# A change to a kernel

A Trainium2 kernel in Tile for eight cores. Each change is traced through the code before it is run; then its result is given, and at the end why.

## The inputs

From the reference program:

~~~python
D_MODEL = 1024
BATCH = 1
SEQ = 512
DEPTH = 1
CHUNK = 64
LEFT_CHUNKS = 8
BAND = (LEFT_CHUNKS + 1) * CHUNK
HEAD_DIM = 64
N_HEADS_A = 8
N_HEADS_B = 8
WIDTH_A = N_HEADS_A * HEAD_DIM
WIDTH_B = N_HEADS_B * HEAD_DIM
MIX_WIDTH = WIDTH_A + WIDTH_B
REL_CLIP = 128
N_REL = 2 * REL_CLIP + 1
SB_BLOCK = 128
MEM_LEN = 256
N_HEADS_MEM = 4
HEAD_DIM_MEM = D_MODEL // N_HEADS_MEM
N_EXPERTS = 32
TOP_K = 4
D_FF = D_MODEL
SWIGLU_LIMIT = 7.0
SWIGLU_ALPHA = 1.702
MOE_BLOCK = 128
LN_EPS = 1e-5
RMS_EPS = 1e-6
DEEPNORM_ALPHA = (2.0 * DEPTH) ** 0.25
DEEPNORM_BETA = (8.0 * DEPTH) ** -0.25
NEG_INF = -1e30
kernel_name = "hybrid_chunked_stickbreaking_memxattn_moe"
_drawn_inputs = setup_float32
def setup_float32(seed: int = 0) -> dict:
    key = jax.random.key(0)
    ks = jax.random.split(key, 20)
    def normal(k, shape, scale):
        return jax.random.normal(k, shape, jnp.float32) * scale
    beta = DEEPNORM_BETA
    x = normal(ks[0], (BATCH, SEQ, D_MODEL), 1.0)
    mem = normal(ks[1], (BATCH, MEM_LEN, D_MODEL), 1.0)
    col_scale = jnp.concatenate([
        jnp.ones((2 * WIDTH_A,), jnp.float32), jnp.full((WIDTH_A,), beta, jnp.float32),
        jnp.ones((2 * WIDTH_B,), jnp.float32), jnp.full((WIDTH_B,), beta, jnp.float32)])
    w_in = normal(ks[2], (DEPTH, D_MODEL, 3 * MIX_WIDTH), D_MODEL ** -0.5) * col_scale
    rel_bias = normal(ks[3], (DEPTH, N_HEADS_A, N_REL), 0.1)
    g_group_a = 1.0 + normal(ks[4], (DEPTH, WIDTH_A), 0.01)
    g_group_b = 1.0 + normal(ks[5], (DEPTH, WIDTH_B), 0.01)
    w_out = normal(ks[6], (DEPTH, MIX_WIDTH, D_MODEL), MIX_WIDTH ** -0.5 * beta)
    w_q_mem = normal(ks[7], (DEPTH, D_MODEL, D_MODEL), D_MODEL ** -0.5)
    kv_scale = jnp.concatenate([jnp.ones((D_MODEL,), jnp.float32), jnp.full((D_MODEL,), beta, jnp.float32)])
    w_kv_mem = normal(ks[8], (DEPTH, D_MODEL, 2 * D_MODEL), D_MODEL ** -0.5) * kv_scale
    w_o_mem = normal(ks[9], (DEPTH, D_MODEL, D_MODEL), D_MODEL ** -0.5 * beta)
    w_router = normal(ks[10], (DEPTH, D_MODEL, N_EXPERTS), D_MODEL ** -0.5)
    b_router = normal(ks[11], (DEPTH, N_EXPERTS), 0.01)
    w_gate_up = normal(ks[12], (DEPTH, N_EXPERTS, D_MODEL, 2 * D_FF), D_MODEL ** -0.5)
    b_gate_up = normal(ks[13], (DEPTH, N_EXPERTS, 2 * D_FF), 0.01)
    w_down = normal(ks[14], (DEPTH, N_EXPERTS, D_FF, D_MODEL), D_FF ** -0.5 * beta)
    b_down = normal(ks[15], (DEPTH, N_EXPERTS, D_MODEL), 0.01)
    ln_g = 1.0 + normal(ks[16], (DEPTH, 3, D_MODEL), 0.01)
    ln_b = normal(ks[17], (DEPTH, 3, D_MODEL), 0.01)
    return {"x": x, "mem": mem, "w_in": w_in, "rel_bias": rel_bias, "g_group_a": g_group_a,
            "g_group_b": g_group_b, "w_out": w_out, "w_q_mem": w_q_mem, "w_kv_mem": w_kv_mem,
            "w_o_mem": w_o_mem, "w_router": w_router, "b_router": b_router, "w_gate_up": w_gate_up,
            "b_gate_up": b_gate_up, "w_down": w_down, "b_down": b_down, "ln_g": ln_g, "ln_b": ln_b}
def setup_float32(seed=0):
    import zlib
    import numpy as np
    out = dict(_drawn_inputs(seed))
    spreads = {}
    factors = {'g_group_a': 7.757, 'g_group_b': 5.345, 'b_router': 3.312, 'b_gate_up': 8.0, 'b_down': 8.0}
    for name, (base, spread) in spreads.items():
        noise = np.random.default_rng([zlib.crc32(name.encode()), seed]).standard_normal(out[name].shape)
        drawn = base * np.exp(spread * noise) if base else spread * noise
        out[name] = jnp.asarray(drawn.astype(out[name].dtype))
    for name, factor in factors.items():
        out[name] = (out[name] * factor).astype(out[name].dtype)
    return out
def setup_inputs():
    return {k: jnp.asarray(v).astype(jnp.bfloat16) for k, v in setup_float32(0).items()}
~~~

## The kernel

This version passes the check below. Parts that the changes do not touch are left out, as marked.

~~~python
import concourse.bass as bass
import concourse.tile as tile
from concourse import mybir
from concourse.dve_ops import TENSOR_MUL_SAT
BF = mybir.dt.bfloat16
F32 = mybir.dt.float32
I32 = mybir.dt.int32
ACTF = mybir.ActivationFunctionType
ALU = mybir.AluOpType
AX = mybir.AxisListType
ENG = mybir.EngineType
GROUPS = [list(range(8))]
ALPHA = 2.0 ** 0.25
NEG = -1e30
def input_shard_spec():
    return {
        "mem": (None, "hbm", None),
        "w_q_mem": (None, None, ("core_a", "core_b")),
        "w_o_mem": (None, ("core_a", "core_b"), None),
        "rel_bias": (None, ("core_a", "core_b", "hbm"), None),
        "w_gate_up": (None, ("core_a", "core_b", "hbm"), None, None),
        "b_gate_up": (None, ("core_a", "core_b", "hbm"), None),
        "w_down": (None, ("core_a", "core_b", "hbm"), None, None),
        "b_down": (None, ("core_a", "core_b", "hbm"), None),
    }
def kernel(tc, ins, outs):
# ... lines 27 to 29 left out
    P = 128
# ... lines 31 to 36 left out
    def ps(shape, dt=F32, name="ps"):
        return psum.tile(shape, dt, name=name, tag="ps")
# ... lines 39 to 44 left out
    def cst(shape, dt, name):
        return const.tile(shape, dt, name=name)
    top.enter_context(tc.manual_schedule(engines={ENG.PE, ENG.DVE, ENG.Activation, ENG.SP}))
    wz = cst([P, 512], BF, "wz")
    nc.vector.memset(wz[:], 0.0)
    def warm(n):
        pw = ps([P, 512], name="pw")
        for _ in range(n):
            nc.tensor.matmul(pw[:], lhsT=wz[:, 0:P], rhs=wz[:], start=True, stop=True)
# ... lines 54 to 63 left out
    x_sb = ap_.tile([P, 4, 1024], BF, name="x_sb")
# ... lines 65 to 67 left out
    wi = ap_.tile([P, 8, 3, 2, 64], BF, name="wi")
    wv = ins["w_in"][0].rearrange("(ko p) (g c) -> p ko g c", p=P, g=6)
    def load_wi(*gs):
        for g in gs:
            nc.sync.dma_start(out=wi[:, :, g % 3, g // 3, :], in_=wv[:, :, g, bass.ds(pid * 64, 64)])
    load_wi(0, 3)
    mem_sb = ap_.tile([P, 1024], BF, name="mem_sb")
    wkv = wring.tile([P, 8, 512], BF, name="wkv", tag="wp")
    wqo = wring.tile([P, 8, 512], BF, name="wqo", tag="wp")
# ... lines 77 to 79 left out
    lng = cst([P, 2, 512], BF, "lng")
    lnb = cst([P, 2, 512], BF, "lnb")
# ... lines 82 to 86 left out
    v_dram = nc.dram_tensor("v_scratch", [640], BF)
    vline = ap_.tile([1, 640], BF, name="vline")
    strip = ap_.tile([P, 512], BF, name="strip")
# ... lines 90 to 123 left out
    qaz = ap_.tile([P, 512], BF, name="qaz")
    qbz = ap_.tile([P, 512], BF, name="qbz")
# ... lines 126 to 156 left out
    iota1 = cst([P, 512], F32, "iota1")
    sel = cst([P, 2, 32], BF, "sel")
    thr = cst([P, 3, 4], F32, "thr")
    bonus = cst([P, 4], F32, "bonus")
    def late_constants():
        nc.gpsimd.iota(iota1[:], [[1, 512]], base=1, channel_multiplier=0, allow_small_or_imprecise_dtypes=True)
        nc.gpsimd.memset(sel[:], 0.0)
        for i in range(3):
            nc.gpsimd.memset(thr[:, i, :], 128.0 * (i + 1))
        for e in range(4):
            nc.gpsimd.memset(bonus[:, e:e + 1], 3.0 - e + (0 if e else 16384.0))
        for jj in range(2):
            sj = sel[:, jj, jj * 16:(jj + 1) * 16]
            for r in range(8):
                nc.gpsimd.affine_select(out=sj, in_=sj, pattern=[[-1, 16]], compare_op=ALU.not_equal, fill=1.0, base=-16 * r, channel_multiplier=1)
    pieces = {}
    order = []
    flying = []
    throttle = [True]
    def stream(dst, src):
        if throttle and len(flying) >= 3:
            nc.values_load_multi_w_load_instructions(flying.pop(0), engines=[ENG.SP], skip_runtime_bounds_check_because="only waits for the load")
        nc.sync.dma_start(out=dst, in_=src)
        flying.append(dst[0:1, 0, 0:2].bitcast(I32))
    wo_v = ins["w_out"][0]
    for h in range(2):
        cs = slice(h * 512, (h + 1) * 512)
        t = wring.tile([P, 8, 512], BF, name="wp", tag="wp")
# ... lines 185 to 198 left out
    def load_next(n):
        for _ in range(n):
            if not queue:
                return
            key = queue.pop(0)
            kind, h = key[0], key[-1]
            e = order[key[1] - 1] if key[1] else 0
            src = ins["w_down" if kind == "d" else "w_gate_up"][0][bass.ds(e, 1)].rearrange("o k c -> (o k) c")
            c0 = h * 512 + (1024 if kind == "u" else 0)
            v = src.rearrange("(k p) c -> p k c", p=P)
            t = wring.tile([P, 8, 512], BF, name="wp", tag="wp")
            pieces[key] = t
            for g in range(2):
                stream(t[:, g * 4:(g + 1) * 4, :], v[:, g * 4:(g + 1) * 4, c0:c0 + 512])
    def hold(ap):
        nc.values_load_multi_w_load_instructions(ap, engines=[ENG.SP], skip_runtime_bounds_check_because="only waits for the data")
    def wcols(k, g):
        return wi[:, k, g].rearrange("p a e -> p (a e)")
    xT = ap_.tile([P, 8, 512], BF, name="xT")
# ... lines 218 to 225 left out
    kab = ap_.tile([P, 512], BF, name="kab")
# ... lines 227 to 235 left out
    nc.scalar.copy(out=kab[:, 256:512], in_=pk[:, 256:512])
    W = [512 - b * P for b in range(4)]
    zs, t1s, t2s, t3s, sps, wts = {}, {}, {}, {}, {}, {}
    ss, nms, pes, sms, pns = {}, {}, {}, {}, {}
    def z_scores(b):
        n = W[b]
        z = zs[b] = ps([P, 512], name="z")
        nc.tensor.matmul(z[:, 0:n], lhsT=kab[:, b * P:(b + 1) * P], rhs=qbz[:, b * P:512], start=True, stop=False)
        nc.tensor.matmul(z[:, 0:P], lhsT=ident[:], rhs=maskb[:], start=False, stop=True)
    def z_min(b):
        t1s[b] = ap_.tile([P, 512], F32, name=f"t1_{b}")
        nc.vector.tensor_scalar(out=t1s[b][:, 0:W[b]], in0=zs[b][:, 0:W[b]], scalar1=40.0, scalar2=None, op0=ALU.min)
    def z_exp(b):
        t2s[b] = t1s[b]
        nc.scalar.activation(out=t2s[b][:, 0:W[b]], in_=t1s[b][:, 0:W[b]], func=ACTF.Exp)
    def z_ln(b):
        t3s[b] = t1s[b]
        nc.scalar.activation(out=t3s[b][:, 0:W[b]], in_=t2s[b][:, 0:W[b]], func=ACTF.Ln, bias=c_one[:])
    def z_sp(b):
        n = W[b]
        sps[b] = ap_.tile([P, 512], BF, name=f"sp{b}")
        nc.vector.tensor_tensor(out=sps[b][:, 0:n], in0=t3s[b][:, 0:n], in1=zs[b][:, 0:n], op=ALU.max)
    def z_sum(b):
        n = W[b]
        for b2 in range(b, -1, -1):
            nc.tensor.matmul(zs[b2][:, W[b2] - n:W[b2]], lhsT=(ltri if b2 == b else nones)[:], rhs=sps[b][:, 0:n], start=False, stop=(b == 3), skip_group_check=True)
    def z_weights(b):
        n = W[b]
        wts[b] = ap_.tile([P, 512], BF, name=f"wt{b}")
        nc.scalar.activation(out=wts[b][:, 0:n], in_=zs[b][:, 0:n], func=ACTF.Exp)
    def a_scores(i):
        n = (i + 1) * P
        s = ss[i] = ps([P, 512], name="s")
        nc.tensor.matmul(s[:, 0:n], lhsT=qaz[:, i * P:(i + 1) * P], rhs=kab[:, 0:n], start=True, stop=False)
        nc.tensor.matmul(s[:, 0:n], lhsT=anti[:], rhs=strip[:, 512 - n:512], start=False, stop=True)
    def a_max(i):
        n = (i + 1) * P
        nms[i] = aw.tile([P, 1], F32, name="nm")
        nc.vector.reduce_max(out=nms[i][:], in_=ss[i][:, 0:n], axis=AX.X, negate=True)
    def a_exp(i):
        n = (i + 1) * P
        pes[i] = aw.tile([P, 512], BF, name="pe")
        sms[i] = aw.tile([P, 1], F32, name="sm")
        nc.scalar.activation(out=pes[i][:, 0:n], in_=ss[i][:, 0:n], func=ACTF.Exp, bias=nms[i][:], accum_out=sms[i][:])
    def a_norm(i):
        n = (i + 1) * P
        ri = aw.tile([P, 1], F32, name="ri")
        nc.vector.reciprocal(out=ri[:], in_=sms[i][:])
        pns[i] = aw.tile([P, 512], BF, name="pn")
        nc.vector.tensor_scalar(out=pns[i][:, 0:n], in0=pes[i][:, 0:n], scalar1=ri[:], scalar2=None, op0=ALU.mult)
    tps, pTs = {}, {}
    def a_turn(i):
        tps[i] = ps([P, 4, P], BF, name="tp")
        for b in range(i + 1):
            nc.tensor.transpose(tps[i][:, b, :], pns[i][:, b * P:(b + 1) * P], ident[:])
    def a_copy(i):
        pTs[i] = aw.tile([P, 4, P], BF, name="pT")
        nc.vector.tensor_copy(out=pTs[i][:, 0:i + 1, :], in_=tps[i][:, 0:i + 1, :])
    def a_out(i):
        for b in range(i + 1):
            nc.tensor.matmul(po[0:64, i * P:(i + 1) * P], lhsT=v_sb[:, b, 0:64], rhs=pTs[i][:, b, :], start=(b == 0), stop=(b == i))
    def b_out(b):
        nc.tensor.matmul(po[64:128, b * P:512], lhsT=v_sb[:, b, 64:128], rhs=wts[b][:, 0:W[b]], start=(b == 0), stop=(b == 3))
    memT = kvp.tile([P, 8, P], BF, name="memT")
    kvT = kvp.tile([P, 4, P], BF, name="kvT")
    wqT = kvp.tile([P, 2, 8, P], BF, name="wqT")
    mn = kvp.tile([P, 2048], BF, name="mn")
    mps = {}
    def mem_turn():
        mps["t"] = ps([P, 8, P], BF)
        for k in range(8):
            nc.tensor.transpose(mps["t"][:, k, :], mem_sb[:, k * P:(k + 1) * P], ident[:])
    def wq_turn(e):
        mps["q", e] = ps([P, 8, P], BF)
        for k in range(8):
            nc.tensor.transpose(mps["q", e][:, k, :], wq[:, k, e * P:(e + 1) * P], ident[:])
    def mem_kv(i):
        if i == 0:
            mps["kv"] = ps([P, 4, P])
        for k in range(8):
            nc.tensor.matmul(mps["kv"][:, i, :], lhsT=wkv[:, k, i * P:(i + 1) * P], rhs=memT[:, k, :], start=(k == 0), stop=(k == 7))
    def mem_m(h):
        mps["m", h] = ps([P, 4, P])
        for k in range(4):
            for e in range(2):
                nc.tensor.matmul(mps["m", h][:, k, :], lhsT=wqT[:, e, h * 4 + k, :], rhs=kvT[:, e, :], start=(e == 0), stop=(e == 1))
    def mem_n(h):
        mps["n", h] = ps([P, 512])
        for e in range(2):
            nc.tensor.matmul(mps["n", h][:], lhsT=kvT[:, 2 + e, :], rhs=wo[:, e, h * 512:(h + 1) * 512], start=(e == 0), stop=(e == 1))
# ... lines 326 to 330 left out
    v_sb = ap_.tile([P, 4, P], BF, name="v_sb")
# ... lines 332 to 348 left out
    nc.scalar.copy(out=v_sb[:], in_=pv[:])
    nc.scalar.copy(out=memT[:], in_=mps["t"][:])
# ... lines 351 to 375 left out
    a_exp(1)
    nc.vector.tensor_copy(out=wqT[:, 1], in_=mps["q", 1][:])
    a_out(3)
    mem_kv(1)
# ... lines 380 to 388 left out
    a_exp(0)
    nc.scalar.copy(out=kvT[:], in_=mps["kv"][:])
    a_turn(1)
    a_out(2)
# ... lines 393 to 398 left out
    oT = kvp.tile([P, 8, 64], F32, name="oT")
# ... lines 400 to 402 left out
    for h in range(2):
        mem_n(h)
    for h, eng in enumerate((nc.scalar.mul, nc.vector.tensor_scalar)):
        o, i = mn[:, h * 512:(h + 1) * 512], mps["m", h][:].rearrange("p k c -> p (k c)")
        if h:
            nc.vector.tensor_scalar(out=o, in0=i, scalar1=1.0 / 16, scalar2=None, op0=ALU.mult)
        else:
            nc.scalar.mul(o, i, 1.0 / 16)
    nc.scalar.copy(out=mn[:, 1024:1536], in_=mps["n", 0][:])
    nc.vector.tensor_copy(out=mn[:, 1536:2048], in_=mps["n", 1][:])
    orx = kvp.tile([P, 8, 64], F32, name="orx")
    MN = [wring.tile([P, 8, 512], BF, name="mnx", tag="wp") for _ in range(4)]
    cs1 = ExitStack()
    cc1 = cs1.enter_context(tc.collective(replica_groups=GROUPS, shared_outs=[orx[:]] + [t[:] for t in MN], sems=3))
    inc_o = cc1.remote_dma_broadcast_einops(orx[:], oT[:], remote_sem=cc1.sems[1], rearrange="R p S f -> S p R f")
    inc_mn = []
    for g in range(2):
        inc_mn.append(sum(cc1.remote_dma_broadcast_einops(MN[i][:], mn[:, i * 512:(i + 1) * 512], remote_sem=cc1.sems[2 * g], repeat="R p f -> S p R f") for i in (2 * g, 2 * g + 1)))
    load_next(1)
    for i in range(4):
        hold(mn[0:1, i * 512:i * 512 + 2].bitcast(I32))
    load_next(4)
    late_constants()
    gT = cst([P, 8], F32, "gT")
    meta = cst([P, 4, 32], F32, "meta")
    bguf, bdnf, pos1, g4f = meta[:, :, 0:16], meta[:, :, 16:24], meta[:, :, 24:28], meta[:, :, 28:32]
    pms_ = ps([P, P], BF)
    nc.tensor.transpose(pms_[:, 0:96], mrow[:], ident[0:96, 0:96])
    nc.tensor.transpose(pms_[:, 96:104], grow[:], ident[0:8, 0:8])
    bgv = pms_[:, 0:64].rearrange("p (e f) -> p e f", e=4)
    nc.vector.tensor_copy(out=gT[:], in_=pms_[:, 96:104])
    nc.vector.tensor_copy(out=bdnf, in_=pms_[:, 64:96].rearrange("p (e f) -> p e f", e=4))
    nc.vector.tensor_copy(out=meta[:, :, 0:8], in_=bgv[:, :, 0:8])
    nc.vector.tensor_scalar(out=meta[:, :, 8:16], in0=bgv[:, :, 8:16], scalar1=7.0, scalar2=None, op0=ALU.add)
    wr_f = cst([P, 8, 32], F32, "wr_f")
    nc.gpsimd.tensor_copy(out=wr_f[:], in_=wr_b[:])
    att.close()
    row = ExitStack()
    rp = row.enter_context(tc.sbuf_pool(name="row", bufs=1))
    rw = row.enter_context(tc.sbuf_pool(name="roww", bufs=2))
    def residual(terms):
        acc = [ps([P, 256], name="acc") for _ in range(2)]
        for c in range(2):
            for i, (m, res) in enumerate(terms):
                nc.tensor.matmul(acc[c][:], lhsT=m[:], rhs=res[:, c * 256:(c + 1) * 256], start=(i == 0), stop=False, skip_group_check=True)
        return acc
    def rows_mm(acc, lhs, name):
        for k in range(8):
            for c in range(2):
                for h in range(2):
                    nc.tensor.matmul(acc[c][h * 64:(h + 1) * 64, :], lhsT=lhs(k), rhs=pieces[(name, h)][:, k, c * 256:(c + 1) * 256], start=False, stop=(k == 7), skip_group_check=True)
    cc1.wait_inc(cc1.sems[1], inc_o, acquire=[orx[:]])
    sq = rp.tile([P, 8, 64], BF, name="sq")
    nc.scalar.activation(out=sq[:, 0:4, :], in_=orx[:, 0:4, :], func=ACTF.Square)
    nc.vector.tensor_tensor(out=sq[:, 4:8, :], in0=orx[:, 4:8, :], in1=orx[:, 4:8, :], op=ALU.mult)
    og = rp.tile([P, 8, 64], F32, name="og")
    nc.vector.tensor_tensor(out=og[:], in0=orx[:], in1=gT[:].unsqueeze(2).broadcast_to([P, 8, 64]), op=ALU.mult)
    pms = ps([P, 64])
    for h in range(8):
        nc.tensor.matmul(pms[:], lhsT=bones[:], rhs=sq[:, h, :], start=(h == 0), stop=(h == 7))
    acc1 = residual([(alpha_hi, xres), (alpha_lo, xres)])
    rstd = rp.tile([P, 64], F32, name="rstd")
    lnr = rp.tile([P, 64], F32, name="lnr")
    nc.scalar.activation(out=lnr[:], in_=pms[:], func=ACTF.Ln, bias=c_rms[:])
    nc.scalar.activation(out=rstd[:], in_=lnr[:], func=ACTF.Exp, scale=-0.5)
    on = rp.tile([P, 8, 64], BF, name="on")
    nc.vector.tensor_tensor(out=on[:], in0=og[:], in1=rstd[:].unsqueeze(1).broadcast_to([P, 8, 64]), op=ALU.mult)
    def layer_norm(acc, l, outs_):
        st = rw.tile([P, 2, 2], F32, name="st")
        rsq = rw.tile([P, 2, 256], BF, name="rsq")
        for c in range(2):
            nc.scalar.activation(out=rsq[:, c], in_=acc[c][:], func=ACTF.Square, accum_out=st[:, c, 1:2])
            nc.vector.reduce_sum(out=st[:, 1 - c, 0:1], in_=acc[1 - c][:], axis=AX.X)
        pm = ps([P, 2])
        for c in range(2):
            nc.tensor.matmul(pm[:], lhsT=pairm[:], rhs=st[:, c, :], start=(c == 0), stop=(c == 1))
        warm(8)
        m2 = rw.tile([P, 2], F32, name="m2")
        nc.vector.tensor_copy(out=m2[:], in_=pm[:])
        nv = rw.tile([P, 1], F32, name="nv")
        nc.vector.tensor_scalar(out=nv[:], in0=m2[:, 0:1], scalar1=m2[:, 0:1], scalar2=1e-5, op0=ALU.mult, op1=ALU.subtract)
        rs = rw.tile([P, 1], F32, name="rs")
        ls = rw.tile([P, 1], F32, name="ls")
        nc.scalar.activation(out=ls[:], in_=nv[:], func=ACTF.Ln, scale=-1.0, bias=m2[:, 1:2])
        nc.scalar.activation(out=rs[:], in_=ls[:], func=ACTF.Exp, scale=-0.5)
        t = rw.tile([P, 512], F32, name="t")
        for c in range(2):
            cs = slice(c * 256, (c + 1) * 256)
            nc.vector.scalar_tensor_tensor(out=t[:, cs], in0=acc[c][:], scalar=m2[:, 0:1], in1=lng[:, l, cs], op0=ALU.subtract, op1=ALU.mult)
        for o in outs_:
            nc.vector.scalar_tensor_tensor(out=o, in0=t[:], scalar=rs[:], in1=lnb[:, l, :], op0=ALU.mult, op1=ALU.add)
    warm(4)
    for g in range(2):
        cc1.wait_inc(cc1.sems[2 * g], inc_mn[g], acquire=[t[:] for t in MN[2 * g:2 * g + 2]])
    cs1.close()
    rows_mm(acc1, lambda k: on[:, k, :], "wout")
    warm(5)
    x1 = rp.tile([P, 512], F32, name="x1")
    x1b = rp.tile([P, 512], BF, name="x1b")
    layer_norm(acc1, 0, [x1b[:], x1[:]])
    pt = ps([P, 4, P], BF)
    for k in range(4):
        nc.tensor.transpose(pt[:, k, :], x1b[:, k * P:(k + 1) * P], ident[:])
    x1T = rp.tile([P, 4, 2, 64], BF, name="x1T")
    nc.vector.tensor_copy(out=x1T[:].rearrange("p k h t -> p k (h t)"), in_=pt[:])
    pss = [ps([P, 256], name="pss") for _ in range(2)]
    for hl in range(2):
        for k in range(8):
            for hh in range(2):
                c = hh * 4 + hl * 2
                nc.tensor.matmul(pss[hl][hh * 64:(hh + 1) * 64, :], lhsT=x1T[:, k % 4, k // 4, :], rhs=MN[k // 4][:, c:c + 2, (k % 4) * P:(k % 4 + 1) * P], start=(k == 0), stop=(k == 7))
    acc2 = residual([(identa, x1)])
    nm2 = rp.tile([P, 2], F32, name="nm2")
    pme = rp.tile([P, 2, 256], BF, name="pme")
    sm2 = rp.tile([P, 2], F32, name="sm2")
    ri2 = rp.tile([P, 2], F32, name="ri2")
    pmn = rp.tile([P, 2, 256], BF, name="pmn")
    for hl in range(2):
        nc.vector.reduce_max(out=nm2[:, hl:hl + 1], in_=pss[hl][:], axis=AX.X, negate=True)
    for hl in range(2):
        nc.scalar.activation(out=pme[:, hl, :], in_=pss[hl][:], func=ACTF.Exp, bias=nm2[:, hl:hl + 1], accum_out=sm2[:, hl:hl + 1])
        nc.vector.reciprocal(out=ri2[:, hl:hl + 1], in_=sm2[:, hl:hl + 1])
        nc.vector.tensor_scalar(out=pmn[:, hl, :], in0=pme[:, hl, :], scalar1=ri2[:, hl:hl + 1], scalar2=None, op0=ALU.mult)
    ptm = ps([P, 4, P], BF)
    for c in range(4):
        nc.tensor.transpose(ptm[:, c, :], pmn[:, c // 2, (c % 2) * P:(c % 2 + 1) * P], ident[:])
    pmT = rp.tile([P, 4, P], BF, name="pmT")
    nc.vector.tensor_copy(out=pmT[:], in_=ptm[:])
    warm(3)
    for h in range(2):
        pieces[("vwo", h)] = MN[2 + h]
    rows_mm(acc2, lambda k: pmT[:, k % 4, k // 4 * 64:(k // 4 + 1) * 64], "vwo")
    warm(5)
    x2 = keep.tile([P, 512], F32, name="x2")
    msg = keep.tile([P, 512], BF, name="msg")
    gmsg = keep.tile([64, 32], BF, name="gmsg")
    layer_norm(acc2, 1, [x2[:], msg[:]])
    ev0 = keep.tile([P, 4, 512], BF, name="ev0")
    ev1 = keep.tile([P, 4, 512], BF, name="ev1")
    evg = keep.tile([P, 4, 32], BF, name="evg")
    ptx = [ps([P, 2, P], F32, name="ptx") for _ in range(2)]
    for k in range(4):
        nc.tensor.transpose(ptx[k // 2][:, k % 2, :], x2[:, k * P:(k + 1) * P], identf[:])
    x2T = rp.tile([P, 4, 2, 64], F32, name="x2T")
    nc.vector.tensor_copy(out=x2T[:, 0:2].rearrange("p k h t -> p k (h t)"), in_=ptx[0][:])
    nc.scalar.copy(out=x2T[:, 2:4].rearrange("p k h t -> p k (h t)"), in_=ptx[1][:])
    plg = ps([64, 32])
    for c in range(8):
        nc.tensor.matmul(plg[:], lhsT=x2T[:, c % 4, c // 4, :], rhs=wr_f[:, c, :], start=(c == 0), stop=(c == 7))
    lg = rp.tile([64, 32], F32, name="lg")
    nc.vector.tensor_tensor(out=lg[:], in0=br[:], in1=plg[:], op=ALU.add)
    warm(14)
    m8 = rp.tile([64, 8], F32, name="m8")
    nc.vector.max(out=m8[:], in_=lg[:])
    nmx = rp.tile([64, 1], F32, name="nmx")
    nc.vector.tensor_scalar(out=nmx[:], in0=m8[:, 0:1], scalar1=-1.0, scalar2=None, op0=ALU.mult)
    el = rp.tile([64, 32], F32, name="el")
    nc.scalar.activation(out=el[:], in_=lg[:], func=ACTF.Exp, bias=nmx[:])
    gs = rp.tile([64, 32], F32, name="gs")
    gsum = rp.tile([64, 1], F32, name="gsum")
    nc.vector.scalar_tensor_tensor(out=gs[:], in0=lg[:], scalar=m8[:, 3:4], in1=el[:], op0=ALU.is_ge, op1=ALU.mult, accum_out=gsum[:])
    gri = rp.tile([64, 1], F32, name="gri")
    nc.vector.reciprocal(out=gri[:], in_=gsum[:])
    nc.vector.tensor_scalar(out=gmsg[:], in0=gs[:], scalar1=gri[:], scalar2=None, op0=ALU.mult)
    wsilu = rp.tile([1, 1], F32, name="wsilu")
    nc.scalar.activation(out=wsilu[:], in_=el[0:1, 0:1], func=ACTF.Silu)
    with tc.collective(replica_groups=GROUPS, shared_outs=[ev0[:], ev1[:], evg[:]], sems=1) as cc:
        i1 = cc.remote_dma_broadcast_einops(ev0[:], msg[0:64, :], remote_sem=cc.sems[0], repeat="R (j q) f -> S (R q) j f", sizes={"j": 4})
        i2 = cc.remote_dma_broadcast_einops(ev1[:], msg[64:128, :], remote_sem=cc.sems[0], repeat="R (j q) f -> S (R q) j f", sizes={"j": 4})
        i3 = cc.remote_dma_broadcast_einops(evg[:], gmsg[:], remote_sem=cc.sems[0], repeat="R (j q) f -> S (R q) j f", sizes={"j": 4})
        cc.wait_inc(cc.sems[0], i1 + i2 + i3, acquire=[ev0[:], ev1[:], evg[:]])
    hold(evg[0:1, 0, 0:2].bitcast(I32))
    throttle.clear()
    load_next(1)
    row.close()
    kvs.close()
    moe = ExitStack()
    mp = moe.enter_context(tc.sbuf_pool(name="moe", bufs=1))
    rw = mp
    SM = [mp.tile([P, 4, 512], BF, name=f"S{i}") for i in range(2)] * 2
    GT = [mp.tile([P, 4, 512], BF, name=f"GT{i}") for i in range(2)]
    yS = [mp.tile([P, 4, 1024], BF, name=f"yS{i}") for i in range(2)]
    xg = mp.tile([P, 8, 512], BF, name="xg", tag="A")
    hT = mp.tile([P, 8, 512], BF, name="hT", tag="B")
    yT = mp.tile([P, 8, 512], BF, name="yT")
    sg = [mp.tile([P, 512], BF, name=f"sg{i}") for i in range(2)]
    up = [mp.tile([P, 512], BF, name=f"up{i}") for i in range(2)]
    gl = [mp.tile([P, 512], BF, name=f"gl{i}") for i in range(2)]
    u0 = [mp.tile([P, 512], BF, name=f"u0{i}") for i in range(2)]
    acc = [mp.tile([P, 4, 512], BF, name=f"accm{h}") for h in range(2)]
    keys, srt = mp.tile([P, 8], F32, name="keys"), mp.tile([P, 8], F32, name="srt")
    nc.vector.memset(keys[:, 4:8], -1.0)
    nc.vector.memset(SM[0][:], 0.0)
    nc.gpsimd.memset(SM[1][:], 0.0)
    for t in GT:
        nc.gpsimd.memset(t[:, 1:4, :], 0.0)
    nc.gpsimd.memset(yT[:], 0.0)
    mk = mp.tile([P, 4, 4], BF, name="mk")
    nc.vector.tensor_scalar(out=mk[:], in0=evg[:, :, bass.ds(pid * 4, 4)].rearrange("p j e -> p e j"), scalar1=0.0, scalar2=None, op0=ALU.is_gt)
    nc.vector.tensor_copy(out=g4f, in_=evg[:, :, bass.ds(pid * 4, 4)].rearrange("p j e -> p e j"))
    dg = mp.tile([P, 4, 4, P], BF, name="dg")
    pn_ = ps([P, 4])
    for j in range(4):
        nc.tensor.matmul(pn_[:], lhsT=onesb[:], rhs=mk[:, :, j], start=(j == 0), stop=(j == 3))
    ppf = ps([P, 4, 4])
    for j in range(4):
        nc.tensor.matmul(ppf[:, :, j], lhsT=utri[:], rhs=mk[:, :, j], start=True, stop=(j == 0))
        for j2 in range(j):
            nc.tensor.matmul(ppf[:, :, j], lhsT=onesb[:], rhs=mk[:, :, j2], start=False, stop=(j2 == j - 1))
    nreg0 = mp.tile([P, 1], I32, name="nreg0")
    nc.vector.tensor_scalar(out=nreg0[:], in0=pn_[:, 0:1], scalar1=1.0, scalar2=None, op0=ALU.max)
    ki, pi = mp.tile([P, 4], I32, name="ki"), mp.tile([P, 4], I32, name="pi")
    nreg = mp.tile([P, 16], I32, name="nreg")
    nc.vector.scalar_tensor_tensor(out=keys[:, 0:4], in0=pn_[:], scalar=4.0, in1=bonus[:], op0=ALU.mult, op1=ALU.add)
    nc.vector.max(out=srt[:], in_=keys[:])
    nc.vector.tensor_copy(out=ki[:], in_=srt[:, 0:4])
    nc.vector.tensor_scalar(out=pi[:], in0=ki[:], scalar1=3, scalar2=3, op0=ALU.bitwise_and, op1=ALU.bitwise_xor)
    nc.vector.scalar_tensor_tensor(out=pos1, in0=ppf[:], scalar=1.0, in1=mk[:], op0=ALU.add, op1=ALU.mult)
    fl = mp.tile([P, 3, 4], F32, name="fl")
    def expert_regs(engines):
        return nc.values_load_multi_w_load_instructions(pi[0:1, 1:4], engines=engines, min_val=0, max_val=3, skip_runtime_bounds_check_because="two bits of an index")[1]
    order.extend(expert_regs([ENG.SP]))
    load_next(6)
    def sort_experts():
        nc.vector.tensor_scalar(out=ki[:], in0=ki[:], scalar1=2, scalar2=1023, op0=ALU.arith_shift_right, op1=ALU.bitwise_and)
        nc.vector.tensor_scalar(out=nreg[:, 0:4], in0=ki[:], scalar1=1, scalar2=None, op0=ALU.max)
        for i, r in enumerate(expert_regs([ENG.DVE])):
            nc.vector.tensor_copy(out=sm_[:, i + 1:i + 2, :], in_=meta[:, bass.ds(r, 1), :])
        nc.vector.tensor_tensor(out=fl[:], in0=ki[:].unsqueeze(1).broadcast_to([P, 3, 4]), in1=thr[:], op=ALU.is_gt)
        nc.vector.tensor_scalar(out=nreg[:, 4:16], in0=fl[:].rearrange("p s e -> p (s e)"), scalar1=127.0, scalar2=1.0, op0=ALU.mult, op1=ALU.add)
    sm_ = mp.tile([P, 4, 32], F32, name="sm_")
    nc.vector.tensor_copy(out=sm_[:, 0, :], in_=meta[:, 0, :])
    bguf, bdnf, pos1, g4f = sm_[:, :, 0:16], sm_[:, :, 16:24], sm_[:, :, 24:28], sm_[:, :, 28:32]
    engs = {ENG.PE: nc.tensor, ENG.DVE: nc.vector, ENG.Activation: nc.scalar}
    shp = {}
    def load_shapes(eng, src, keys_):
        _, vals = nc.values_load_multi_w_load_instructions(
            src, engines=[eng], min_val=1, max_val=512,
            skip_runtime_bounds_check_because="a count of 512 tokens clamped to at least 1, or 1 + 127 * {0, 1}")
        for s in sorted(set(s for _, s in keys_)):
            es = [(e, v) for (e, s_), v in zip(keys_, vals) if s_ == s]
            for fam in ((0,) if s == 0 else ((1, 2) if eng == ENG.PE else (2,))):
                n0 = len([1 for k in shp if k[0] == eng])
                regs = [engs[eng].shape_register(n0 + i) for i in range(len(es))]
                engs[eng].move_shape(regs, [[(1, v), (128, 4)] if fam == 2 else [(1, v)] for _, v in es])
                for r, (e, _) in zip(regs, es):
                    shp[(eng, e, s, fam)] = r
    def dyn(ap, eng, e, s, fam):
        return ap.shape_from_register(shp[(eng, e, s, fam)])
    D = lambda ap, e, s=0, fam=0: dyn(ap, ENG.DVE, e, s, fam)
    A = lambda ap, e, s=0, fam=0: dyn(ap, ENG.Activation, e, s, fam)
    T = lambda ap, e, s=0, fam=0: dyn(ap, ENG.PE, e, s, fam)
    for eng in (ENG.DVE, ENG.PE, ENG.Activation):
        load_shapes(eng, nreg0[0:1, :], [(0, 0)])
    def one_hot(e):
        for j in range(4):
            nc.vector.tensor_scalar(out=D(SM[e][:, j, :], e), in0=D(iota1[:], e), scalar1=pos1[:, e, j:j + 1], scalar2=None, op0=ALU.is_equal)
    def gather(e):
        for c in range(8):
            pg = ps([P, 512], name="pg")
            src_t = ev0 if c < 4 else ev1
            for j in range(4):
                nc.tensor.matmul(T(pg[:], e), lhsT=src_t[:, j, (c % 4) * P:(c % 4 + 1) * P], rhs=T(SM[e][:, j, :], e), start=(j == 0), stop=(j == 3))
            if c % 2 == 0:
                nc.vector.tensor_copy(out=D(xg[:, c, :], e), in_=D(pg[:], e))
            else:
                nc.scalar.activation(out=A(xg[:, c, :], e), in_=A(pg[:], e), func=ACTF.Copy)
    def gate_up(e, hooks=()):
        def finish(f):
            i = f % 2
            nc.vector.tensor_scalar(out=D(up[i][:], e), in0=D(u0[i][:], e), scalar1=14.0, scalar2=6.0, op0=ALU.min, op1=ALU.subtract)
            nc.vector.custom_op(TENSOR_MUL_SAT, out=D(hT[:, f, :], e), in0=D(sg[i][:], e), in1=D(up[i][:], e), s0=3e38, s1=-3e38)
        for f in range(8):
            pgt = ps([P, 512], name="pgt")
            put = ps([P, 512], name="put")
            fs = slice((f % 4) * P, (f % 4 + 1) * P)
            for c in range(8):
                nc.tensor.matmul(T(pgt[:], e), lhsT=pieces[("g", e, f // 4)][:, c, fs], rhs=T(xg[:, c, :], e), start=(c == 0), stop=(c == 7))
            for c in range(8):
                nc.tensor.matmul(T(put[:], e), lhsT=pieces[("u", e, f // 4)][:, c, fs], rhs=T(xg[:, c, :], e), start=(c == 0), stop=(c == 7))
            i = f % 2
            nc.vector.tensor_scalar(out=D(gl[i][:], e), in0=D(pgt[:], e), scalar1=bguf[:, e, f:f + 1], scalar2=7.0, op0=ALU.add, op1=ALU.min)
            nc.scalar.activation(out=A(sg[i][:], e), in_=A(gl[i][:], e), func=ACTF.Silu, scale=1.702)
            nc.scalar.activation(out=A(u0[i][:], e), in_=A(put[:], e), func=ACTF.Relu, bias=bguf[:, e, 8 + f:9 + f])
            if f:
                finish(f - 1)
            if f == 3:
                load_next(2)
            if f < len(hooks):
                hooks[f]()
        finish(7)
        load_next(2)
    def gate_diag(e):
        for j in range(4):
            nc.gpsimd.tensor_scalar(out=dg[:, e, j, :], in0=ident[:], scalar1=g4f[:, e, j:j + 1], scalar2=None, op0=ALU.mult)
    def slots(e):
        for s in range(4):
            pb = ps([P, 4, P], name="pb")
            for j in range(4):
                o, r = pb[:, j, :], dg[:, e, j, :]
                if s:
                    o, r = T(o, e, s, 1), T(r, e, s, 1)
                nc.tensor.matmul(o, lhsT=SM[e][:, j, s * P:(s + 1) * P], rhs=r, start=True, stop=True)
            o, r = GT[e % 2][:, s, :], pb[:].rearrange("p j t -> p (j t)")
            if s:
                o, r = D(o, e, s, 2), D(r, e, s, 2)
            nc.vector.tensor_copy(out=o, in_=r)
    def down(e, hf):
        for c in range(hf * 4, hf * 4 + 4):
            pd = ps([P, 512], name="pd")
            for f in range(8):
                nc.tensor.matmul(T(pd[:], e), lhsT=pieces[("d", e, hf)][:, f, (c % 4) * P:(c % 4 + 1) * P], rhs=T(hT[:, f, :], e), start=(f == 0), stop=(f == 7))
            if c % 2 == 0:
                nc.vector.tensor_scalar(out=D(yT[:, c, :], e), in0=D(pd[:], e), scalar1=1.0 / 1.702, scalar2=bdnf[:, e, c:c + 1], op0=ALU.mult, op1=ALU.add)
            else:
                nc.scalar.activation(out=A(yT[:, c, :], e), in_=A(pd[:], e), func=ACTF.Identity, scale=1.0 / 1.702, bias=bdnf[:, e, c:c + 1])
        load_next(1)
    def turn(e, hf):
        for s in range(4):
            pyt = ps([P, 4, P], F32, name="pyt")
            for c in range(4):
                o, r = pyt[:, c, :], ident[:]
                if s:
                    o, r = T(o, e, s, 1), T(r, e, s, 1)
                nc.tensor.matmul(o, lhsT=yT[:, hf * 4 + c, s * P:(s + 1) * P], rhs=r, start=True, stop=True)
            o, r = yS[e % 2][:, s, hf * 512:(hf + 1) * 512], pyt[:].rearrange("p c t -> p (c t)")
            if (s + hf) % 2:
                if s:
                    o, r = A(o, e, s, 2), A(r, e, s, 2)
                nc.scalar.activation(out=o, in_=r, func=ACTF.Copy)
            else:
                if s:
                    o, r = D(o, e, s, 2), D(r, e, s, 2)
                nc.vector.tensor_copy(out=o, in_=r)
    def back(pc, ee, j, hf, start, stop):
        hs = slice(hf * 512, (hf + 1) * 512)
        js = slice(j * P, (j + 1) * P)
        for s in range(4):
            o, r = pc[:], yS[ee % 2][:, s, hs]
            if s:
                o, r = T(o, ee, s, 2), T(r, ee, s, 2)
            nc.tensor.matmul(o, lhsT=GT[ee % 2][:, s, js], rhs=r, start=(start and s == 0), stop=(stop and s == 3))
    def combine01(j):
        for hf in range(2):
            pc = ps([P, 512], name="pc")
            back(pc, 0, j, hf, True, False)
            back(pc, 1, j, hf, False, True)
            nc.scalar.copy(out=acc[hf][:, j, :], in_=pc[:])
    def combine(dst, e, j):
        for hf in range(2):
            pc = ps([P, 512], name="pc")
            back(pc, e, j, hf, True, True)
            o = dst[:, j, hf * 512:(hf + 1) * 512]
            if hf:
                nc.scalar.copy(out=o, in_=pc[:])
            else:
                nc.vector.tensor_copy(out=o, in_=pc[:])
    def both(fn, *a):
        for hf in range(2):
            fn(*a, hf)
    counts = (nreg[0:1, 1:4], [(1, 0), (2, 0), (3, 0)])
    tiles = (nreg[0:1, 4:16], [(e, s) for s in range(1, 4) for e in range(4)])
    def clear(t):
        nc.gpsimd.memset(t, 0.0)
    one_hot(0)
    gather(0)
    sort_experts()
    load_shapes(ENG.DVE, *counts)
    one_hot(1)
    for e in range(4):
        gate_diag(e)
    gate_up(0)
    for eng in (ENG.PE, ENG.Activation):
        load_shapes(eng, *counts)
    gather(1)
    for eng in (ENG.DVE, ENG.PE, ENG.Activation):
        load_shapes(eng, *tiles)
    both(down, 0)
    def slots01():
        slots(0)
        clear(SM[2][:])
        slots(1)
        clear(SM[3][:])
    gate_up(1, [lambda: both(turn, 0), slots01, lambda: None, lambda: None, lambda: one_hot(2)])
    gather(2)
    both(down, 1)
    gate_up(2, [lambda: both(turn, 1)] + [lambda j=j: combine01(j) for j in range(4)] + [lambda: one_hot(3)])
    for t in GT:
        clear(t[:, 1:4, :])
    gather(3)
    both(down, 2)
    def late(shape, name):
        return wring.tile(shape, BF, name=name, tag="wp")
    acc2 = late([P, 4, 1024], "acc2")
    gate_up(3, [lambda: both(turn, 2), lambda: slots(2)] + [lambda j=j: combine(acc2, 2, j) for j in range(4)] + [lambda: slots(3)])
    rvA = late([P, 4, 1024], "rvA")
    rvC = late([P, 4, 1024], "rvC")
# ... lines 800 to 803 left out
    def sums(a, rv, stop):
        for q in range(4):
            for jj in range(2):
                nc.tensor.matmul(pfs[a][q * 32:(q + 1) * 32, :], lhsT=sel[:, jj, :], rhs=rv[:, a * 2 + jj, q * 256:(q + 1) * 256], start=False, stop=(stop and jj == 1), skip_group_check=True)
    l3 = [[mp.tile([P, n], F32, name=f"l3_{a}{i}") for i, n in enumerate([2, 2, 1, 1, 1])] for a in range(2)]
    t_ = [mp.tile([P, 256], F32, name=f"t_{a}") for a in range(2)]
    jk = [mp.tile([P, 256], BF, name=f"jk_{a}") for a in range(2)]
    fo = [mp.tile([P, 256], BF, name=f"fo_{a}") for a in range(2)]
    def last_square(a):
        nc.scalar.activation(out=jk[a][:], in_=pfs[a][:], func=ACTF.Square, accum_out=l3[a][0][:, 1:2])
    def last_sum(a):
        nc.vector.reduce_sum(out=l3[a][0][:, 0:1], in_=pfs[a][:], axis=AX.X)
    def last_scale(a):
        st_, m2_, nv_, ls_, rs_ = l3[a]
        pm = ps([P, 2])
        nc.tensor.matmul(pm[:], lhsT=pairl[:], rhs=st_[:], start=True, stop=True)
        nc.vector.tensor_copy(out=m2_[:], in_=pm[:])
        nc.vector.tensor_scalar(out=nv_[:], in0=m2_[:, 0:1], scalar1=m2_[:, 0:1], scalar2=1e-5, op0=ALU.mult, op1=ALU.subtract)
        nc.scalar.activation(out=ls_[:], in_=nv_[:], func=ACTF.Ln, scale=-1.0, bias=m2_[:, 1:2])
        nc.scalar.activation(out=rs_[:], in_=ls_[:], func=ACTF.Exp, scale=-0.5)
        nc.vector.scalar_tensor_tensor(out=t_[a][:], in0=pfs[a][:], scalar=m2_[:, 0:1], in1=lng2[:], op0=ALU.subtract, op1=ALU.mult)
    def last_out(cc, a):
        nc.vector.scalar_tensor_tensor(out=fo[a][:], in0=t_[a][:], scalar=l3[a][4][:], in1=lnb2[:], op0=ALU.mult, op1=ALU.add)
        return sum(cc.remote_dma_broadcast_einops(osb[:, a, :, q, :], fo[a][q * 32:(q + 1) * 32, :], remote_sem=cc.sems[3 + a], repeat="R (j q) f -> S (R q) j f", sizes={"j": 2}) for q in range(4))
    with tc.collective(replica_groups=GROUPS, shared_outs=[rvA[:], rvC[:], rvB[:], osb[:]], sems=5) as cc:
# ... lines 829 to 833 left out
        def last_residual(a, qs):
            for q in qs:
                o = q // 2 * 64 + a * 32
                nc.tensor.matmul(pfs[a][q * 32:(q + 1) * 32, :], lhsT=identa[:, o:o + 32], rhs=x2[:, q % 2 * 256:(q % 2 + 1) * 256], start=True, stop=False, skip_group_check=True)
# ... lines 838 to 874 left out
~~~

## The check

Each version is built for the chip and then run in the instruction-level simulator with its race detector on. The run must end, and the outputs must be finite and agree with the reference within bounds. A version can fail by a data race, a semaphore race, a deadlock, NaN or inf, wrong values, a read of memory that it has not written, or a refusal by the build. The simulator fills memory that was never written with NaN and refuses most reads of bytes that still belong to an earlier tile. Tile gives a tile its slot at its first write; tiles of one tag take their slots in the order in which the code first writes them, while other ready work may be reordered; a deadlock over slots is found when the kernel is built.

## Change 1, to the kernel above

~~~diff
--- before.py
+++ after.py
@@ -409,7 +409,6 @@
         else:
             nc.scalar.mul(o, i, 1.0 / 16)
     nc.scalar.copy(out=mn[:, 1024:1536], in_=mps["n", 0][:])
-    nc.vector.tensor_copy(out=mn[:, 1536:2048], in_=mps["n", 1][:])
     orx = kvp.tile([P, 8, 64], F32, name="orx")
     MN = [wring.tile([P, 8, 512], BF, name="mnx", tag="wp") for _ in range(4)]
     cs1 = ExitStack()
@@ -418,7 +417,6 @@
     inc_mn = []
     for g in range(2):
         inc_mn.append(sum(cc1.remote_dma_broadcast_einops(MN[i][:], mn[:, i * 512:(i + 1) * 512], remote_sem=cc1.sems[2 * g], repeat="R p f -> S p R f") for i in (2 * g, 2 * g + 1)))
-    load_next(1)
     for i in range(4):
         hold(mn[0:1, i * 512:i * 512 + 2].bitcast(I32))
     load_next(4)
@@ -431,32 +429,31 @@
     nc.tensor.transpose(pms_[:, 96:104], grow[:], ident[0:8, 0:8])
     bgv = pms_[:, 0:64].rearrange("p (e f) -> p e f", e=4)
     nc.vector.tensor_copy(out=gT[:], in_=pms_[:, 96:104])
-    nc.vector.tensor_copy(out=bdnf, in_=pms_[:, 64:96].rearrange("p (e f) -> p e f", e=4))
-    nc.vector.tensor_copy(out=meta[:, :, 0:8], in_=bgv[:, :, 0:8])
-    nc.vector.tensor_scalar(out=meta[:, :, 8:16], in0=bgv[:, :, 8:16], scalar1=7.0, scalar2=None, op0=ALU.add)
     wr_f = cst([P, 8, 32], F32, "wr_f")
     nc.gpsimd.tensor_copy(out=wr_f[:], in_=wr_b[:])
     att.close()
     row = ExitStack()
     rp = row.enter_context(tc.sbuf_pool(name="row", bufs=1))
     rw = row.enter_context(tc.sbuf_pool(name="roww", bufs=2))
+    CS = [slice(0, 384), slice(384, 512)]
     def residual(terms):
-        acc = [ps([P, 256], name="acc") for _ in range(2)]
+        acc = [ps([P, c.stop - c.start], name="acc") for c in CS]
         for c in range(2):
             for i, (m, res) in enumerate(terms):
-                nc.tensor.matmul(acc[c][:], lhsT=m[:], rhs=res[:, c * 256:(c + 1) * 256], start=(i == 0), stop=False, skip_group_check=True)
+                nc.tensor.matmul(acc[c][:], lhsT=m[:], rhs=res[:, CS[c]], start=(i == 0), stop=False, skip_group_check=True)
         return acc
     def rows_mm(acc, lhs, name):
-        for k in range(8):
-            for c in range(2):
+        for c in range(2):
+            for k in range(8):
                 for h in range(2):
-                    nc.tensor.matmul(acc[c][h * 64:(h + 1) * 64, :], lhsT=lhs(k), rhs=pieces[(name, h)][:, k, c * 256:(c + 1) * 256], start=False, stop=(k == 7), skip_group_check=True)
+                    nc.tensor.matmul(acc[c][h * 64:(h + 1) * 64, :], lhsT=lhs(k), rhs=pieces[(name, h)][:, k, CS[c]], start=False, stop=(k == 7), skip_group_check=True)
     cc1.wait_inc(cc1.sems[1], inc_o, acquire=[orx[:]])
     sq = rp.tile([P, 8, 64], BF, name="sq")
     nc.scalar.activation(out=sq[:, 0:4, :], in_=orx[:, 0:4, :], func=ACTF.Square)
     nc.vector.tensor_tensor(out=sq[:, 4:8, :], in0=orx[:, 4:8, :], in1=orx[:, 4:8, :], op=ALU.mult)
     og = rp.tile([P, 8, 64], F32, name="og")
     nc.vector.tensor_tensor(out=og[:], in0=orx[:], in1=gT[:].unsqueeze(2).broadcast_to([P, 8, 64]), op=ALU.mult)
+    nc.vector.tensor_copy(out=mn[:, 1536:2048], in_=mps["n", 1][:])
     pms = ps([P, 64])
     for h in range(8):
         nc.tensor.matmul(pms[:], lhsT=bones[:], rhs=sq[:, h, :], start=(h == 0), stop=(h == 7))
@@ -467,12 +464,15 @@
     nc.scalar.activation(out=rstd[:], in_=lnr[:], func=ACTF.Exp, scale=-0.5)
     on = rp.tile([P, 8, 64], BF, name="on")
     nc.vector.tensor_tensor(out=on[:], in0=og[:], in1=rstd[:].unsqueeze(1).broadcast_to([P, 8, 64]), op=ALU.mult)
-    def layer_norm(acc, l, outs_):
+    nc.vector.tensor_copy(out=bdnf, in_=pms_[:, 64:96].rearrange("p (e f) -> p e f", e=4))
+    nc.vector.tensor_copy(out=meta[:, :, 0:8], in_=bgv[:, :, 0:8])
+    nc.vector.tensor_scalar(out=meta[:, :, 8:16], in0=bgv[:, :, 8:16], scalar1=7.0, scalar2=None, op0=ALU.add)
+    def layer_norm(acc, l):
         st = rw.tile([P, 2, 2], F32, name="st")
-        rsq = rw.tile([P, 2, 256], BF, name="rsq")
+        rsq = rw.tile([P, 512], BF, name="rsq")
         for c in range(2):
-            nc.scalar.activation(out=rsq[:, c], in_=acc[c][:], func=ACTF.Square, accum_out=st[:, c, 1:2])
-            nc.vector.reduce_sum(out=st[:, 1 - c, 0:1], in_=acc[1 - c][:], axis=AX.X)
+            nc.scalar.activation(out=rsq[:, CS[c]], in_=acc[c][:], func=ACTF.Square, accum_out=st[:, c, 1:2])
+            nc.vector.reduce_sum(out=st[:, c, 0:1], in_=acc[c][:], axis=AX.X)
         pm = ps([P, 2])
         for c in range(2):
             nc.tensor.matmul(pm[:], lhsT=pairm[:], rhs=st[:, c, :], start=(c == 0), stop=(c == 1))
@@ -487,24 +487,27 @@
         nc.scalar.activation(out=rs[:], in_=ls[:], func=ACTF.Exp, scale=-0.5)
         t = rw.tile([P, 512], F32, name="t")
         for c in range(2):
-            cs = slice(c * 256, (c + 1) * 256)
-            nc.vector.scalar_tensor_tensor(out=t[:, cs], in0=acc[c][:], scalar=m2[:, 0:1], in1=lng[:, l, cs], op0=ALU.subtract, op1=ALU.mult)
-        for o in outs_:
-            nc.vector.scalar_tensor_tensor(out=o, in0=t[:], scalar=rs[:], in1=lnb[:, l, :], op0=ALU.mult, op1=ALU.add)
+            nc.vector.scalar_tensor_tensor(out=t[:, CS[c]], in0=acc[c][:], scalar=m2[:, 0:1], in1=lng[:, l, CS[c]], op0=ALU.subtract, op1=ALU.mult)
+        def emit(o, cs):
+            nc.vector.scalar_tensor_tensor(out=o[:, cs], in0=t[:, cs], scalar=rs[:], in1=lnb[:, l, cs], op0=ALU.mult, op1=ALU.add)
+        return emit
     warm(4)
     for g in range(2):
         cc1.wait_inc(cc1.sems[2 * g], inc_mn[g], acquire=[t[:] for t in MN[2 * g:2 * g + 2]])
     cs1.close()
     rows_mm(acc1, lambda k: on[:, k, :], "wout")
-    warm(5)
+    warm(2)
     x1 = rp.tile([P, 512], F32, name="x1")
     x1b = rp.tile([P, 512], BF, name="x1b")
-    layer_norm(acc1, 0, [x1b[:], x1[:]])
+    emit = layer_norm(acc1, 0)
+    for c in range(2):
+        emit(x1b, slice(c * 256, (c + 1) * 256))
     pt = ps([P, 4, P], BF)
     for k in range(4):
         nc.tensor.transpose(pt[:, k, :], x1b[:, k * P:(k + 1) * P], ident[:])
     x1T = rp.tile([P, 4, 2, 64], BF, name="x1T")
     nc.vector.tensor_copy(out=x1T[:].rearrange("p k h t -> p k (h t)"), in_=pt[:])
+    emit(x1, slice(0, 512))
     pss = [ps([P, 256], name="pss") for _ in range(2)]
     for hl in range(2):
         for k in range(8):
@@ -532,11 +535,13 @@
     for h in range(2):
         pieces[("vwo", h)] = MN[2 + h]
     rows_mm(acc2, lambda k: pmT[:, k % 4, k // 4 * 64:(k // 4 + 1) * 64], "vwo")
-    warm(5)
+    warm(2)
     x2 = keep.tile([P, 512], F32, name="x2")
     msg = keep.tile([P, 512], BF, name="msg")
     gmsg = keep.tile([64, 32], BF, name="gmsg")
-    layer_norm(acc2, 1, [x2[:], msg[:]])
+    emit = layer_norm(acc2, 1)
+    for c in range(2):
+        emit(x2, slice(c * 256, (c + 1) * 256))
     ev0 = keep.tile([P, 4, 512], BF, name="ev0")
     ev1 = keep.tile([P, 4, 512], BF, name="ev1")
     evg = keep.tile([P, 4, 32], BF, name="evg")
@@ -545,6 +550,7 @@
         nc.tensor.transpose(ptx[k // 2][:, k % 2, :], x2[:, k * P:(k + 1) * P], identf[:])
     x2T = rp.tile([P, 4, 2, 64], F32, name="x2T")
     nc.vector.tensor_copy(out=x2T[:, 0:2].rearrange("p k h t -> p k (h t)"), in_=ptx[0][:])
+    emit(msg, slice(0, 512))
     nc.scalar.copy(out=x2T[:, 2:4].rearrange("p k h t -> p k (h t)"), in_=ptx[1][:])
     plg = ps([64, 32])
     for c in range(8):
@@ -573,7 +579,7 @@
         cc.wait_inc(cc.sems[0], i1 + i2 + i3, acquire=[ev0[:], ev1[:], evg[:]])
     hold(evg[0:1, 0, 0:2].bitcast(I32))
     throttle.clear()
-    load_next(1)
+    load_next(2)
     row.close()
     kvs.close()
     moe = ExitStack()
@@ -611,27 +617,27 @@
             nc.tensor.matmul(ppf[:, :, j], lhsT=onesb[:], rhs=mk[:, :, j2], start=False, stop=(j2 == j - 1))
     nreg0 = mp.tile([P, 1], I32, name="nreg0")
     nc.vector.tensor_scalar(out=nreg0[:], in0=pn_[:, 0:1], scalar1=1.0, scalar2=None, op0=ALU.max)
+    nc.vector.scalar_tensor_tensor(out=pos1, in0=ppf[:], scalar=1.0, in1=mk[:], op0=ALU.add, op1=ALU.mult)
     ki, pi = mp.tile([P, 4], I32, name="ki"), mp.tile([P, 4], I32, name="pi")
     nreg = mp.tile([P, 16], I32, name="nreg")
-    nc.vector.scalar_tensor_tensor(out=keys[:, 0:4], in0=pn_[:], scalar=4.0, in1=bonus[:], op0=ALU.mult, op1=ALU.add)
-    nc.vector.max(out=srt[:], in_=keys[:])
-    nc.vector.tensor_copy(out=ki[:], in_=srt[:, 0:4])
-    nc.vector.tensor_scalar(out=pi[:], in0=ki[:], scalar1=3, scalar2=3, op0=ALU.bitwise_and, op1=ALU.bitwise_xor)
-    nc.vector.scalar_tensor_tensor(out=pos1, in0=ppf[:], scalar=1.0, in1=mk[:], op0=ALU.add, op1=ALU.mult)
     fl = mp.tile([P, 3, 4], F32, name="fl")
     def expert_regs(engines):
         return nc.values_load_multi_w_load_instructions(pi[0:1, 1:4], engines=engines, min_val=0, max_val=3, skip_runtime_bounds_check_because="two bits of an index")[1]
-    order.extend(expert_regs([ENG.SP]))
-    load_next(6)
+    def rank_experts():
+        nc.vector.scalar_tensor_tensor(out=keys[:, 0:4], in0=pn_[:], scalar=4.0, in1=bonus[:], op0=ALU.mult, op1=ALU.add)
+        nc.vector.max(out=srt[:], in_=keys[:])
+        nc.vector.tensor_copy(out=ki[:], in_=srt[:, 0:4])
+        nc.vector.tensor_scalar(out=pi[:], in0=ki[:], scalar1=3, scalar2=3, op0=ALU.bitwise_and, op1=ALU.bitwise_xor)
+        order.extend(expert_regs([ENG.SP]))
+        load_next(6)
     def sort_experts():
         nc.vector.tensor_scalar(out=ki[:], in0=ki[:], scalar1=2, scalar2=1023, op0=ALU.arith_shift_right, op1=ALU.bitwise_and)
         nc.vector.tensor_scalar(out=nreg[:, 0:4], in0=ki[:], scalar1=1, scalar2=None, op0=ALU.max)
-        for i, r in enumerate(expert_regs([ENG.DVE])):
-            nc.vector.tensor_copy(out=sm_[:, i + 1:i + 2, :], in_=meta[:, bass.ds(r, 1), :])
+        for i, r in enumerate(expert_regs([ENG.Activation])):
+            nc.scalar.copy(out=sm_[:, i + 1:i + 2, :], in_=meta[:, bass.ds(r, 1), :])
         nc.vector.tensor_tensor(out=fl[:], in0=ki[:].unsqueeze(1).broadcast_to([P, 3, 4]), in1=thr[:], op=ALU.is_gt)
         nc.vector.tensor_scalar(out=nreg[:, 4:16], in0=fl[:].rearrange("p s e -> p (s e)"), scalar1=127.0, scalar2=1.0, op0=ALU.mult, op1=ALU.add)
     sm_ = mp.tile([P, 4, 32], F32, name="sm_")
-    nc.vector.tensor_copy(out=sm_[:, 0, :], in_=meta[:, 0, :])
     bguf, bdnf, pos1, g4f = sm_[:, :, 0:16], sm_[:, :, 16:24], sm_[:, :, 24:28], sm_[:, :, 28:32]
     engs = {ENG.PE: nc.tensor, ENG.DVE: nc.vector, ENG.Activation: nc.scalar}
     shp = {}
@@ -654,9 +660,10 @@
     T = lambda ap, e, s=0, fam=0: dyn(ap, ENG.PE, e, s, fam)
     for eng in (ENG.DVE, ENG.PE, ENG.Activation):
         load_shapes(eng, nreg0[0:1, :], [(0, 0)])
-    def one_hot(e):
-        for j in range(4):
-            nc.vector.tensor_scalar(out=D(SM[e][:, j, :], e), in0=D(iota1[:], e), scalar1=pos1[:, e, j:j + 1], scalar2=None, op0=ALU.is_equal)
+    def one_hot(e, js=range(4)):
+        for j in js:
+            pos = meta[:, 0, 24 + j:25 + j] if e == 0 else pos1[:, e, j:j + 1]
+            nc.vector.tensor_scalar(out=D(SM[e][:, j, :], e), in0=D(iota1[:], e), scalar1=pos, scalar2=None, op0=ALU.is_equal)
     def gather(e):
         for c in range(8):
             pg = ps([P, 512], name="pg")
@@ -765,13 +772,14 @@
     def clear(t):
         nc.gpsimd.memset(t, 0.0)
     one_hot(0)
+    nc.scalar.copy(out=sm_[:, 0, :], in_=meta[:, 0, :])
+    rank_experts()
     gather(0)
     sort_experts()
     load_shapes(ENG.DVE, *counts)
-    one_hot(1)
     for e in range(4):
         gate_diag(e)
-    gate_up(0)
+    gate_up(0, [lambda: None, lambda: one_hot(1, [0]), lambda: one_hot(1, [1]), lambda: one_hot(1, [2]), lambda: one_hot(1, [3])])
     for eng in (ENG.PE, ENG.Activation):
         load_shapes(eng, *counts)
     gather(1)
~~~

### Trace

1. The diff in order.
   - `nc.vector.tensor_copy(out=mn[:, 1536:2048], in_=mps["n", 1][:])` leaves its place before `cc1` and reappears after `og`.
   - `load_next(1)` before the holds goes, and the later `load_next(1)` becomes `load_next(2)` (tag "wp", list `queue`).
   - The three writes of `meta[:, :, 0:24]` from `pms_` move after `on`.
   - `CS` splits `acc` into 384 and 128 columns, and `rows_mm` runs c outside k.
   - `layer_norm` returns `emit`; `x1b`, `x1`, `x2`, `msg` are written by `emit` calls.
   - `warm(5)` becomes `warm(2)` twice.
   - `pos1` is computed earlier, and the ranking moves into `rank_experts`.
   - The `sm_` copies go to ScalarE.
   - `one_hot` takes `js` and reads `meta` for e = 0; `one_hot(1)` becomes hooks of `gate_up(0)`.

2. The `mn` move. Writers of `mn` in the printed code are `mn[:, h * 512:(h + 1) * 512]` for h = 0 and 1 (columns 0 to 1023), the ScalarE copy to 1024:1536, and the VectorE copy to 1536:2048. After the change the first three still come before `cc1`. The last now comes after `cc1.wait_inc(cc1.sems[1], inc_o, acquire=[orx[:]])` and after the two VectorE operations on `sq` and `og`.

3. Readers of `mn`. The broadcast loop has g = 0 with i = 0, 1 and g = 1 with i = 2, 3.
   - i = 0 sends columns 0:512, i = 1 sends 512:1024, i = 2 sends 1024:1536: all written earlier.
   - i = 3 sends `mn[:, 1536:2048]` into `MN[3][:]`, and no earlier statement has written those columns.
   - `hold(mn[0:1, i * 512:i * 512 + 2].bitcast(I32))` at i = 3 loads columns 1536 and 1537 on SP, also ahead of the write.

4. Can something still place the VectorE write before the send? Tile takes dependencies from the order in which accesses are traced. With the read traced first, the later copy is a write after a read, so it is held until the read is done. That edge runs the wrong way for the data. `manual_schedule` lists DVE, so the copy is also behind `orx` use on VectorE. The send therefore takes the old contents on every schedule, and no data race arises, since the accesses are ordered.

5. Could an unprinted line write those columns? Lines 400 to 402 are left out, and `mps["n", 1]` is produced only by `mem_n(1)` in the loop after them. The real product can therefore be in `mn` only through a line after that loop, and all lines from there to `cc1` are printed. An earlier fill of `mn` in left-out lines cannot be excluded from the print alone; it would turn the fault into wrong values, since the sent half would lack the product. Nothing printed suggests such a fill: the previous version overwrote all four quarters.

6. What follows from the read. `MN[3]` becomes `pieces[("vwo", 1)]`, and `rows_mm(acc2, ...)` multiplies by it on output partitions 64 to 127. If the unwritten bytes passed through, the simulator's NaN fill would reach `acc2`, `x2` and the router. The read itself, by the broadcast and by the SP load, precedes any arithmetic on it.

7. The delayed PSUM reads. Does holding `mps["n", 1]` and `pms_` longer block the tag "ps" ring? The copy of `mps["n", 1]` precedes `pms` in the code. `pms_` is read until after `on`, while `pms` and two `acc` tiles are allocated ahead of those reads. The number of buffers is in a left-out line, so the sum cannot be formed; none of the added reads waits on a later slot that is printed as blocked. Left open, with low weight.

8. The loads. Before: 1 + 4 + 1 + 6 = 12. After: 4 + 2 + 6 = 12. The first six keys are taken while `order` is empty in both; they must have `key[1]` = 0, as in the passing sequence, so `order[key[1] - 1]` is not evaluated early. The order of tag "wp" first writes is unchanged: four `MN`, then the pieces. Closed by the equal running total before `order.extend`.

9. The `acc` split. `CS` covers 0:384 and 384:512, 512 columns in all; 384 fp32 is 1536 bytes, within a 2 KiB bank. `residual` opens each `acc` with `start=(i == 0)`, and the row products use `start=False`, so the bits that the Trainium skill's PSUM page describes are set by the residual on all 128 partitions before the half-partition products add to them. c outside k changes only the order. `st[:, c, 0:1]` and `st[:, c, 1:2]` are written for both c, and the `pm` products sum over c; the unequal halves are correct because sums, not means, are added.

10. `emit`. It closes over `t`, `rs`, `l`, all assigned in its own call. `x1b` halves precede its transposes; `emit(x1, slice(0, 512))` precedes `residual([(identa, x1)])`. `x2` halves precede `transpose(ptx...)`; `msg` is written before its broadcasts. Names and ranges agree.

11. `meta` and `sm_`. The moved writes of `bdnf` and columns 0 to 15 still precede any `sm_` copy. The moved `pos1` line runs before the name is rebound to `sm_`, so it writes `meta[:, :, 24:28]`; `one_hot(0)` reads `meta[:, 0, 24 + j:25 + j]`, the same columns. `sm_[:, 0, :]` is copied on ScalarE before `gate_up(0)` reads `bguf`. The other three rows use registers loaded on ScalarE, the engine that uses them. Operands are SBUF fp32, legal for ScalarE.

12. The hooks. `one_hot(1, [j])` for j = 0 to 3 runs at f = 1 to 4, after `load_shapes(ENG.DVE, *counts)` gives the VectorE shape for expert 1, and before `gather(1)` reads `SM[1]`. `pi` is written in `rank_experts` before both register loads, and `ki` is shifted only in `sort_experts`, later. Closed.

13. Weighing. Steps 7 to 12 leave nothing certain. Steps 2 to 5 give a fault on every schedule: the i = 3 broadcast and the fourth hold read `mn[:, 1536:2048]` before its only printed writer. The first thing met is expected to be that read of never-written memory; NaN further on is the next likeliest report, and wrong values would need an unseen earlier fill.

Verdict before the run: it reads memory that it has not written, or goes out of bounds (chance of passing: 3 in 100).

### Result

The version read memory that it had not written, or went out of bounds.

~~~text
concourse.bass_interp.WorkerFailure: Worker process crashed during simulation: 1 (exit code 1), 2 (exit code 1), 6 (exit code 1), 7 (exit code 1), 8 (exit code 1)
Worker 1 raised RuntimeError: Attempt to read data for sbuf tensor mn_357 (id: 54) accessed memory that's uninitialized
(The other workers' errors are in this exception's `raised`, and on stderr.)
~~~

## Trying a fix

Step 3 found it: the uninitialized tensor in the message, mn_357 on Worker 1, is `mn`, whose columns 1536:2048 are sent and held ahead of their copy. The repair is to write them before `cc1`, ahead of the i = 3 broadcast and hold; a hold cannot supply them.

~~~diff
--- before.py
+++ after.py
@@ -410,4 +410,5 @@
             nc.scalar.mul(o, i, 1.0 / 16)
     nc.scalar.copy(out=mn[:, 1024:1536], in_=mps["n", 0][:])
+    nc.vector.tensor_copy(out=mn[:, 1536:2048], in_=mps["n", 1][:])
     orx = kvp.tile([P, 8, 64], F32, name="orx")
     MN = [wring.tile([P, 8, 512], BF, name="mnx", tag="wp") for _ in range(4)]
@@ -454,5 +455,4 @@
     og = rp.tile([P, 8, 64], F32, name="og")
     nc.vector.tensor_tensor(out=og[:], in0=orx[:], in1=gT[:].unsqueeze(2).broadcast_to([P, 8, 64]), op=ALU.mult)
-    nc.vector.tensor_copy(out=mn[:, 1536:2048], in_=mps["n", 1][:])
     pms = ps([P, 64])
     for h in range(8):
~~~

All four quarters of `mn` are again written before the broadcasts and the four holds, so every sent byte has a writer. The restored copy also ends the long life of `mps["n", 1]`. The rest of the change then runs for the first time: `pms_` stays live beside `pms` and both `acc` tiles, and the ScalarE register copies and split `one_hot` hooks are untested. Equal load totals and ordered writers make a second fault unlikely. Chance of passing: 88 in 100.

The patched version passed the check.

The run confirms that all four quarters of `mn` are written before the sends, and the rest of change 1, the `rank_experts` move and the `one_hot` hooks included, passed together; no hunk was tested alone, and the patched version was not run on a chip. The patch cures the fault and adds no order that the passing kernel lacked. It gives up one part of the change, the later place of the copy.

## Why change 1 failed

Tile takes dependencies from the traced order of accesses. A copy traced after its readers waits for them, and no edge makes them wait for its data. The message supplies the other half: here a read of never-written bytes stopped the run. In the passing kernel the traced place ahead of `cc1` protected these columns.

A chip would be harmed too: the code would send stale bytes into `MN[3]`, which `rows_mm(acc2, ...)` multiplies as `pieces[("vwo", 1)]`.

The trace in hindsight. The forecast before the first run was right. Steps 3 and 4 decided it, and step 5 supports them.

Loose, not false: step 4's "The send therefore takes the old contents" has the order right, but in the simulator the columns had never been written, and the run stopped at a read. The message's "uninitialized" also settles step 5's doubt about an unseen fill.

Step 6's conditional claim, NaN downstream, was not tested.

Step 7 rested on the left-out buffer count; the patched version keeps the delayed `pms_` reads, so they build and run. It does not keep the delayed read of `mps["n", 1]`, but the failing version reached the simulator, and a deadlock over slots is found at the build. Step 8's claim on the first six keys rested on left-out lines; the patched version keeps those counts and passed.

To carry over. When a write is moved to a later place, list every reader that needs its data in any of those columns, broadcasts and waiting loads included, and check that none is traced before the new place.
